# Two-layer transformer encoder with split-precision matmuls and three attention kinds

A Trainium2 kernel in raw Bass, and a series of changes to it. Each change is traced through the code, then its result is given.

Each layer runs 360 weight units, unrolled in Python: projections, output projection, and an up/down MLP, with the attention work spread between the early units. The sync engine streams weights into the eight slots of `raw_ring`, the scalar engine copies each unit into one of four `w_hi` slots, and for most units the vector engine subtracts to get `w_lo`. Activations are kept the same way as a high and a low part in `xt` and `ht`, and the tensor engine adds three products of these parts in PSUM. At the start, `x` is transposed panel by panel, scaled by the `norm1_g` gains on the vector engine, copied to the high part on the scalar engine and subtracted to the low part. Every order between engines is an explicit semaphore wait, whose target is mostly computed by `Place.at` from the layer and the step.

## The inputs

The reference program's inputs, by name, type and shape:

~~~text
x: float32 [1, 256, 2048]
norm1_g: float32 [2, 2048]
w_in: float32 [2, 2048, 4352]
a_qnorm_g: float32 [2, 64]
a_knorm_g: float32 [2, 64]
a_rel_bias: float32 [2, 8, 257]
b_qnorm_g: float32 [2, 64]
b_knorm_g: float32 [2, 64]
b_sinks: float32 [2, 16]
c_qnorm_g: float32 [2, 64]
c_knorm_g: float32 [2, 64]
c_lambda_q1: float32 [2, 64]
c_lambda_k1: float32 [2, 64]
c_lambda_q2: float32 [2, 64]
c_lambda_k2: float32 [2, 64]
c_subln_g: float32 [2, 128]
w_out: float32 [2, 2048, 2048]
norm2_g: float32 [2, 2048]
w_up: float32 [2, 2048, 8192]
w_down: float32 [2, 8192, 2048]
~~~

## The kernel

This version passes the check below. Parts that the changes do not touch are left out, as marked.

~~~python
from contextlib import ExitStack
import concourse.bass as bass
import numpy as np
from concourse import mybir
F32 = mybir.dt.float32
F32R = mybir.dt.float32r
I32 = mybir.dt.int32
ALU = mybir.AluOpType
ACT = mybir.ActivationFunctionType
AX_X = mybir.AxisListType.X
P = 128
D = 2048
SEQ = 256
DEPTH = 2
CHUNK = 64
HD = 64
EPS = 1e-6
MASKED = -8e30
RT = SEQ // P
KT = D // P
IN_W = 4352
D_FF = 4 * D
CW = 512
REL = 128
RB = 2 * REL + 1
EXT = 384
PROJ = [("Cq", 2816, 512), ("Ck", 3328, 512), ("Cv", 3840, 512), ("Bkv", 2560, 256), ("Bq0", 1536, 512),
        ("Bq1", 2048, 512), ("Aq", 0, 512), ("Ak", 512, 512), ("Av", 1024, 512)]
NPROJ = len(PROJ)
UPC = 8
QK = [0, 1, 3, 4, 5, 6, 7]
ROPED = [0, 1, 3, 4, 5]
PU = NPROJ * UPC
PAIRS_CB, PAIRS_A = [6, 7, 2, 3, 4, 5], [0, 1]
OUT = ([(c, k) for c in (0, 1) for k in PAIRS_CB] + [(c, k) for k in PAIRS_A for c in (0, 1)]
       + [(c, k) for c in (2, 3) for k in PAIRS_CB + PAIRS_A])
OUT_LAST = {c: PU + max(i for i, u in enumerate(OUT) if u[0] == c) for c in range(4)}
UP0 = PU + len(OUT)
LOOP0 = UP0 + 32
LOOPS, LOOP_UNITS = 3, 64
DOWN3 = LOOP0 + LOOPS * LOOP_UNITS
UNITS = DOWN3 + 32
AHEAD = 4
RAWS = 8
FIRST_LOADS = 4
CHUNKS = NPROJ + 4 + 48
EVICTIONS = [(CHUNKS - 1) // 2, CHUNKS // 2]
LOOP_EVICTIONS = 6
SUMMED_UNITS = list(range(55, 83, 2))
VECTOR_SPLITS = UNITS - len(SUMMED_UNITS)
POOL_SCALES = {61: 6, 69: 7}
JOBS = 32
PAIRS = JOBS // 2
PAIR_AT = {**{25 + 4 * h: h for h in range(4)}, **{49 + 2 * n: 4 + n for n in range(8)}, **{71 + 2 * n: 12 + n for n in range(4)}}
EXPS = {s + 1: n for s, n in PAIR_AT.items()}
COMBINE = {s + 3: n for s, n in PAIR_AT.items() if n < 4}
WEIGHT = {s + 2: n for s, n in PAIR_AT.items() if n >= 4}
FILLS = 28
PROBS_T = {**{s + 5: n for s, n in PAIR_AT.items() if n < 4},
           **{s + 3 + m: 2 * n - 4 + m for s, n in PAIR_AT.items() if n >= 4 for m in range(2)}}
VALUES = {s + (7 if n < 4 else 5): n for s, n in PAIR_AT.items()}
MIXES = len(VALUES)
POST_C = {46: 0, 56: 1}
T_USE = {**{n + 3: ("x1", 5 + n) for n in range(3)}, 14: ("qk", 0, 0), 15: ("qk", 0, 1), 23: ("qk", 1, 0), 24: ("qk", 1, 1),
# ... lines 65 to 73 left out
T_STEPS = sorted(T_USE)
T_NUMBER = {s: n for n, s in enumerate(T_STEPS)}
T_USES = len(T_STEPS)
T_BEFORE = 6
PANEL_STEPS = [s for s in T_STEPS if T_USE[s][0] != "qk"]
PANEL_NUMBER = {s: n for n, s in enumerate(PANEL_STEPS)}
PANELS = len(PANEL_STEPS)
PANELS_BEFORE = 5
PANEL_OF_MIX = {T_USE[s][1]: n for n, s in enumerate(PANEL_STEPS) if T_USE[s][0] == "mixC"}
FIRST_X2 = min(n for n, s in enumerate(PANEL_STEPS) if T_USE[s][0] == "x2")
NORM_AT = {11: (0, 1), 13: (0, 0), 20: (1, 1), 22: (1, 0), 38: (3, 0), 45: (4, 0), 46: (4, 1), 52: (5, 0), 54: (5, 1),
           58: (6, 0), 60: (6, 1), 66: (7, 0), 68: (7, 1)}
NORMS = list(NORM_AT.values())
ROPES = [(0, 0), (1, 0), (3, 0), (3, 1), (4, 0), (4, 1), (5, 0), (5, 1)]
STATS_AT = {8 * c + 7 + 1: c for c in QK}
EARLY_PANELS = [s for s in PANEL_STEPS if s < UPC]
FIRST_HI = {**{s: [s + 3] for s in range(6)}, 6: [9, 10], 7: [11]}
FIRST_SPLITS = {**{s: [s + 2] for s in range(6)}, 6: [8, 9], 7: [10, 11]}
# ... lines 92 to 95 left out
C_ID, C_MASK, C_MASKB, C_COS, C_SIN, CONSTS = 0, 128, 384, 640, 704, 768
def seen(j):
    return P + (CHUNK if 8 <= j < 24 else 0)
CONST_COS = P
CONST_SIN, CONST_MASK, CONST_MASKB = CONST_COS + 64, CONST_COS + 128, CONST_COS + 132
ON_CHIP = CONST_MASKB + 4
BIG = 3.0e38
def lam_init(layer):
    return 0.8 - 0.6 * float(np.exp(-0.3 * layer))
def vector_splits(n):
    return n - sum(u < n for u in SUMMED_UNITS)
def before(n, parity):
    return (n - 1) // 2 if parity == 0 else n // 2
def encoder(nc, x_in, norm1_g, w_in, a_qnorm_g, a_knorm_g, a_rel_bias, b_qnorm_g, b_knorm_g, b_sinks, c_qnorm_g,
            c_knorm_g, c_lambda_q1, c_lambda_k1, c_lambda_q2, c_lambda_k2, c_subln_g, w_out, norm2_g, w_up, w_down,
            consts, out):
    with ExitStack() as ctx:
        def sb(name, shape, dt=F32):
            return ctx.enter_context(nc.sbuf_tensor(name, shape, dt))
        def sem(name):
            return ctx.enter_context(nc.semaphore(name))
# ... lines 117 to 153 left out
        psum = ctx.enter_context(nc.psum_tensor("psum", [P, 8, CW], F32))
# ... lines 155 to 157 left out
        ext_dram = nc.dram_tensor("ext_bias", (DEPTH, 8, EXT), F32, kind="Internal").ap()
        ident = const[:, 0:P]
        start_banks = [acc[:, n, :] for n in range(4)] + [ps_t[:, :]]
        def banks(n):
            return [acc[:, 2 * (n % 2) + r, :] for r in range(RT)] if n else [psum[:, 6, :], psum[:, 7, :]]
        def up_banks(n):
            return psum[:, 4 * (n % 2):4 * (n % 2) + 4, :]
# ... lines 165 to 199 left out
        h_hi = sem("h_hi")
        h_done = sem("h_done")
        bias_loaded = sem("bias_loaded")
        x_loaded = [sem(f"x_loaded{k}") for k in range(8)]
        ident_loaded, g1_loaded, const_loaded, rows_loaded, misc_loaded, rel_loaded, lam_loaded = (
            sem(f"{n}_loaded") for n in ("ident", "g1", "const", "rows", "misc", "rel", "lam"))
        cos_loaded, gains_loaded = sem("cos_loaded"), sem("gains_loaded")
        rows_t = sem("rows_t")
        lam_dot, lam_exp = sem("lam_dot"), sem("lam_exp")
        ext_ready, ext_stored = sem("ext_ready"), sem("ext_stored")
        cur_ready = sem("cur_ready")
        dve_chain, pool_chain = sem("dve_chain"), sem("pool_chain")
        zeroed = sem("zeroed")
        stored = sem("stored")
        row0_done, row0_out = sem("row0_done"), sem("row0_out")
        H_CHUNKS = 16
        class Place:
            def __init__(self, l, i=None):
                self.l, self.i = l, i
            def at(self, per_layer, n, per_turn=0):
                v = self.l * per_layer + n
                return v if self.i is None else v + self.i * per_turn
            def unit(self, u):
                return self.at(UNITS, u, LOOP_UNITS)
            def evictions(self, chunk):
                p = chunk % 2
                return self.at(EVICTIONS[p], before(chunk, p) + 1, LOOP_EVICTIONS)
        def lo_sum_of(pl, u):
            n = SUMMED_UNITS.index(u)
            return lo_summed[n % 2], 16 * pl.at(len(SUMMED_UNITS) // 2, n // 2 + 1)
        def mlp_steps(first, kinds):
            s, n = first, {UP0: 13, LOOP0: 17, DOWN3: 17 + 36}[first]
            for kind in kinds:
# ... lines 233 to 244 left out
        def layer_steps(eng, l, do_mix, do_mlp):
            pl = Place(l)
            for s in range(UP0):
                do_mix(pl, s)
            for st in mlp_steps(UP0, ["up"]):
                do_mlp(pl, *st)
            for i in range(LOOPS):
                for st in mlp_steps(LOOP0, ["down", "up"]):
                    do_mlp(Place(l, i), *st)
            for st in mlp_steps(DOWN3, ["down"]):
                do_mlp(pl, *st)
        def proj_or_out(s):
            if s < PU:
                return s // UPC, s % UPC, PROJ[s // UPC][2]
            c, k = OUT[s - PU]
            return NPROJ + c, k, CW
        def bcast(ap, shape):
            return ap.to_broadcast(shape)
        def late_chunk(s, part, c, k, lag):
            if part == "up":
                if k == lag and c > 0:
                    return c - 1, (c - 1) + (0 if s < LOOP0 else 4)
                return None
            if c == 0 and k == lag:
                return 3, 3 if s < DOWN3 else 3 + 4 * LOOPS
            return None
        def used(pl, s):
            return pl.l < DEPTH - 1 or s < DOWN3
        def load_x(eng, k):
            cols = slice(k * 2 * P, (k + 1) * 2 * P)
            eng.dma_start(x[:, :, cols], x_in[0, :, cols].rearrange("(r p) n -> p r n", p=P)).then_inc(x_loaded[k], 16)
        block = ctx.enter_context(nc.Block())
        @block.sync
        def _(sp):
            def load(pl, u, w, width, offset, cols):
                if u - RAWS in SUMMED_UNITS:
                    sp.wait_ge(*lo_sum_of(pl, u - RAWS))
                else:
                    sp.wait_ge(split_done, pl.at(VECTOR_SPLITS, vector_splits(u - RAWS + 1) + RAWS, LOOP_UNITS))
                sp.dma_start(raw_ring[:, u % RAWS, :, 0:cols],
                             bass.AP(w.tensor, offset, [[width, P], [P * width, 2], [1, cols]])).then_inc(raw_loaded[u % RAWS], 16)
            def load_proj(pl, u, layer):
                chunk, k, cols = proj_or_out(u % UNITS)
                load(pl, u, w_in, IN_W, layer * (D * IN_W) + (k * 2 * P * IN_W + PROJ[chunk][1]), cols)
            def mix(pl, s):
                u = s + FIRST_LOADS
                if pl.l == 0 and s == 12:
                    sp.dma_start(const[:, CONST_MASK:ON_CHIP], bass.AP(consts.tensor, C_MASK, [[CONSTS, P], [CHUNK, 8], [1, 1]]), allow_slow_non_contiguous=True).then_inc(const_loaded, 16)
                if pl.l == 0 and s < 4:
                    load_x(sp, 4 + s)
# ... lines 295 to 301 left out
                if s == 36:
                    sp.wait_ge(ext_stored, 16)
                    at = pl.l * (8 * EXT) + 1 + CHUNK
                    sp.wait_ge(maxed, pl.at(JOBS, 1))
                    sp.dma_start(bias_t[0:CHUNK, :, CHUNK:SEQ],
                                 bass.AP(ext_dram.tensor, at, [[1, CHUNK], [EXT, 8], [1, SEQ - CHUNK]])).then_inc(bias_loaded, 16)
                    sp.dma_start(bias_t[CHUNK:P, :, :],
                                 bass.AP(ext_dram.tensor, at, [[1, CHUNK], [EXT, 8], [1, SEQ]])).then_inc(bias_loaded, 16)
            def load_up(pl, u, c, k):
                i = 0 if pl.i is None else pl.i
                col = (c + (0 if u < LOOP0 else 4)) * CW + i * (4 * CW)
                load(pl, u, w_up, D_FF, pl.l * (D * D_FF) + k * 2 * P * D_FF + col, CW)
            def load_down(pl, u, c, k, past=False):
                i = 0 if pl.i is None else pl.i
                row = (c // 4 + (2 * LOOPS if past else 0)) * (D_FF // 8) + k * 2 * P
                load(pl, u, w_down, D, pl.l * (D_FF * D) + i * (2 * (D_FF // 8) * D) + (row * D + (c % 4) * CW), CW)
# ... lines 318 to 324 left out
                        load_down(pl, u, 0, n - 4 * UPC)
                    else:
                        load_down(pl, u, 8, n - 4 * UPC)
                else:
                    n = c * 4 + k + FIRST_LOADS
                    if n < 32:
                        load_down(pl, u, n // 4, n % 4, s >= DOWN3)
                    elif s < DOWN3:
                        load_up(pl, u, 0, n - 32)
                    elif pl.l < DEPTH - 1:
                        load_proj(pl, u, pl.l + 1)
            assert DEPTH == 2
            sp.dma_start(rows[R_G1:R_G1 + DEPTH * KT, :], norm1_g.rearrange("l (k p) -> (l k) p", p=P)).then_inc(g1_loaded, 16)
            for u in range(FIRST_LOADS):
                load_x(sp, u)
                load_proj(Place(0), u, 0)
            for l in range(DEPTH):
                layer_steps(sp, l, mix, mlp)
            for c in range(4):
                n = CHUNKS - 4 + c
                if c == 3:
                    sp.wait_ge(row0_out, 1)
                    sp.dma_start(out[0, 0:P, c * CW:(c + 1) * CW], x[:, 0, c * CW:(c + 1) * CW]).then_inc(stored, 16)
                    sp.wait_ge(evicted[n % 2], Place(DEPTH - 1).evictions(n) + 1)
                    sp.dma_start(out[0, P:SEQ, c * CW:(c + 1) * CW], x[:, 1, c * CW:(c + 1) * CW]).then_inc(stored, 16)
                    break
                sp.wait_ge(evicted[n % 2], Place(DEPTH - 1).evictions(n) + 1)
                sp.dma_start(out[0, :, c * CW:(c + 1) * CW].rearrange("(r p) n -> p r n", p=P),
                             x[:, :, c * CW:(c + 1) * CW]).then_inc(stored, 16)
            sp.wait_ge(stored, 16 * 5)
        @block.tensor
        def _(pe):
            def unit_is_split(pl, u):
                if u in SUMMED_UNITS:
                    pe.wait_ge(*lo_sum_of(pl, u))
                else:
                    pe.wait_ge(split_done, pl.at(VECTOR_SPLITS, vector_splits(u + 1) + RAWS, LOOP_UNITS))
            def rows_unit(pl, u, src, kts, chunk, first, last, cols):
                slot, p, bank = u % AHEAD, chunk % 2, banks(chunk)
                if first and chunk:
                    pe.wait_ge(evicted[p], pl.evictions(chunk))
                if first and not chunk:
                    pe.wait_ge(maxed, pl.at(JOBS, 1))
                    pe.wait_ge(pt_copied, pl.at(FILLS, 1))
                pe.wait_ge(hi_ready, pl.unit(u + 1))
                final = pl.l == DEPTH - 1 and u == UNITS - 1
                tiles = [(j, kt, r) for j, kt in enumerate(kts) for r in range(RT)]
                for group in [[t for t in tiles if t[2] == r] for r in range(RT)] if final else [tiles]:
                    for j, kt, r in group:
                        for n, t in enumerate(src):
                            pe.matmul(bank[r][:, 0:cols], t[:, kt, r * P:(r + 1) * P], w_hi[:, slot, j, 0:cols],
                                      start=first and j == 0 and n == 0, stop=False, skip_group_check=True)
                    unit_is_split(pl, u)
                    for j, kt, r in group:
                        mm = pe.matmul(bank[r][:, 0:cols], src[0][:, kt, r * P:(r + 1) * P], w_lo[:, slot, j, 0:cols],
                                       start=False, stop=last and j == 1, skip_group_check=True)
                    if final and r == 0:
                        mm.then_inc(row0_done, 1)
                mm.then_inc(unit_done, 1)
            def up_unit(pl, u, k, chunk):
                slot, p, bank = u % AHEAD, chunk % 2, up_banks(chunk)
                if k == 0:
                    pe.wait_ge(evicted[p], pl.evictions(chunk))
                pe.wait_ge(hi_ready, pl.unit(u + 1))
                tiles = [(2 * k + j, f, slot, j) for j in range(2) for f in range(4)]
                for kt, f, w, j in tiles:
                    both = xt_both[:, kt, :, :].rearrange("p h q -> p (h q)")
                    pe.matmul(bank[:, f, :], w_hi[:, w, j, f * P:(f + 1) * P], both, start=kt == 0, stop=False, skip_group_check=True)
                unit_is_split(pl, u)
                for kt, f, w, j in tiles:
                    mm = pe.matmul(bank[:, f, 0:SEQ], w_lo[:, w, j, f * P:(f + 1) * P], xt[0][:, kt, :], start=False,
                                   stop=kt == KT - 1, skip_group_check=True)
                mm.then_inc(unit_done, 1)
            def warm(n):
                for _ in range(n):
                    pe.transpose(ps_rows[:, 0:P], ident, ident)
            def transposes(blocks, bank=ps_t):
                for n, b in enumerate(blocks):
                    mm = pe.transpose(bank[:, n * P:(n + 1) * P], b, ident)
                mm.then_inc(t_ready, 1)
            def x_panel(k):
                return [x[:, r, kt * P:(kt + 1) * P] for kt in (2 * k, 2 * k + 1) for r in range(RT)]
            def use_t(pl, s):
# ... lines 408 to 419 left out
                else:
                    c = use[1] // 2
                    n = NPROJ + c if use[0] == "x2" else CHUNKS - 4 + c
                    if use[0] == "x1" and c >= 2 and s < PU:
                        pe.wait_ge(evicted[n % 2], pl.at(EVICTIONS[n % 2], 1))
                    else:
                        pe.wait_ge(evicted[n % 2], Place(pl.l).evictions(n) + 1)
                    blocks = x_panel(use[1])
                pe.wait_ge(t_free, pl.at(T_USES, T_BEFORE + T_NUMBER[s]))
                pe.wait_ge(pv_copied, pl.at(MIXES, 1 + sum(v <= s for v in VALUES)))
                transposes(blocks)
            def scores(pl, n):
# ... lines 432 to 443 left out
                for m, h in enumerate(halves):
                    lo = seen(2 * n)
                    pe.matmul(ps_s[m][:, lo:3 * P], q[h, b, P:2 * P], k[h, kb, lo - P:SEQ], start=True, stop=True).then_inc(scored, 1)
            def job_of(f):
                return 2 * f if f < 4 else f + 4
            def transpose_probs(pl, f):
                j = job_of(f)
                if f < 4:
                    pe.wait_ge(combined, pl.at(4, f + 1))
                else:
                    pe.wait_ge(weighted, pl.at(PAIRS - 4, (f - 4) // 2 + 1))
                pe.wait_ge(pt_copied, pl.at(FILLS, f + 1))
                for n in range(3):
                    mm = pe.transpose(ps_p[:, n * P:(n + 1) * P], probs[:, j % 4, n * P:(n + 1) * P], ident)
                mm.then_inc(pt_ready, 1)
            def values(pl, s, n):
                f = n if n < 4 else 2 * n - 4
                chunk = 2 if n < 4 else 3 if n < 12 else 8
                pe.wait_ge(evicted[chunk % 2], pl.evictions(chunk) + 1)
                pe.wait_ge(pt_copied, pl.at(FILLS, f + (2 if n < 4 else 3)))
                pe.wait_ge(pv_copied, pl.at(MIXES, n + 1))
                pe.wait_ge(t_free, pl.at(T_USES, T_BEFORE + sum(t < s for t in T_STEPS)))
                if n < 4:
                    v, t = [v_ca[:, t, n * P:(n + 1) * P] for t in range(RT)], probs_t[:, f % 3, :]
                    pe.matmul(ps_v[:, 0:P], t[:, 0:P], v[0], start=True, stop=True)
                    pe.matmul(ps_v[:, P:2 * P], t[:, P:2 * P], v[0], start=True, stop=False)
                    pe.matmul(ps_v[:, P:2 * P], t[:, 2 * P:3 * P], v[1], start=False, stop=True).then_inc(pv_ready, 1)
                    return
                heads = []
# ... lines 473 to 476 left out
                        v = [v_ca[:, t, (2 * (n - 12) + m) * HD:(2 * (n - 12) + m + 1) * HD] for t in range(RT)]
                    heads.append((ps_v[m * HD:(m + 1) * HD, :], v, probs_t[:, (f + m) % 3, :]))
                for o, v, t in heads:
                    cols = 2 * P if n >= 12 else P + CHUNK
                    pe.matmul(o[:, 0:cols], v[0], t[:, 0:cols], start=True, stop=False, skip_group_check=True)
                for o, v, t in heads:
                    mm = pe.matmul(o[:, P:2 * P], v[1], t[:, 2 * P:3 * P], start=False, stop=True, skip_group_check=True)
                mm.then_inc(pv_ready, 1)
            def mix(pl, s):
                chunk, k, cols = proj_or_out(s)
                if s < PU:
                    if chunk == 0:
                        pe.wait_ge(panel_done, pl.at(PANELS, k + 1))
                    rows_unit(pl, s, xt, (2 * k, 2 * k + 1), chunk, k == 0, k == UPC - 1, cols)
                else:
                    if k >= 6:
                        pe.wait_ge(panel_done, pl.at(PANELS, PANELS_BEFORE + PANEL_OF_MIX[k] + 1))
                    else:
                        pe.wait_ge(pv_copied, pl.at(MIXES, (2 * k + 1 if k >= 2 else 2 * k + 13) + 2))
                    rows_unit(pl, s, ht, (2 * k, 2 * k + 1), chunk, k == PAIRS_CB[0], k == PAIRS_A[1], cols)
                if pl.l == 0 and s < 3:
                    first_panel(2 + s)
                if pl.l == 0 and s == 18:
                    pe.wait_ge(rows_loaded, 16 * 4)
                    pe.transpose(ps_rows[:, 0:ROWS], rows, const[0:ROWS, 0:ROWS]).then_inc(rows_t, 1)
                if s in VALUES:
                    values(pl, s, VALUES[s])
# ... lines 504 to 509 left out
            def mlp(pl, s, part, buf, c, k, n):
                if part == "up":
                    if s < LOOP0 and c == 0:
                        pe.wait_ge(panel_done, pl.at(PANELS, PANELS_BEFORE + FIRST_X2 + k + 1))
                    if s == UP0:
                        pe.wait_ge(maxed, pl.at(JOBS, JOBS + 1))
# ... lines 516 to 520 left out
                else:
                    if k == 0 and c % 4 == 0:
                        done = (4 if s >= DOWN3 else 0) + 2 * (buf + 1) + (8 if s >= DOWN3 else 0)
                        pe.wait_ge(h_done, pl.at(H_CHUNKS, done, 4))
                    rows_unit(pl, s, ht, (8 * buf + 2 * k, 8 * buf + 2 * k + 1), n, k == 0, k == 3, CW)
                if s in T_USE and used(pl, s):
                    use_t(pl, s)
            pe.sem_inc(unit_done, AHEAD)
            pe.wait_ge(zeroed, 1)
            for _ in range(3):
                pe.matmul(ps_rows[:, 0:P], panel[:, 0, 0, 0:P], panel[:, 0, 0, 0:P], start=True, stop=True)
            pe.wait_ge(ident_loaded, 16)
            pe.wait_ge(g1_loaded, 16)
            n_g1 = DEPTH * KT
            pe.transpose(psum[:, 6, 0:n_g1], rows[0:n_g1, :], const[0:n_g1, 0:n_g1]).then_inc(t_ready, 1)
            def first_panel(k):
                pe.wait_ge(x_loaded[k], 16)
                transposes(x_panel(k), start_banks[k])
            warm(6)
            first_panel(0)
            warm(10)
            first_panel(1)
            warm(2)
            for l in range(DEPTH):
                layer_steps(pe, l, mix, mlp)
        @block.scalar
        def _(act):
            def split_hi(pl, u, cols=CW):
                act.wait_ge(raw_loaded[u % RAWS], pl.at(16 * UNITS // RAWS, 16 * (u // RAWS + 1), 16 * LOOP_UNITS // RAWS))
                act.wait_ge(unit_done, pl.unit(u + 1))
                act.copy(w_hi[:, u % AHEAD, :, 0:cols], raw_ring[:, u % RAWS, :, 0:cols]).then_inc(hi_ready, 1)
                if u in SUMMED_UNITS:
                    act.activation(w_lo[:, u % AHEAD, :, :], raw_ring[:, u % RAWS, :, :], ACT.Copy, scale=-1.0).then_inc(lo_negated, 1)
            def hi_of_panel(pl, s, n=None):
                if n is None:
                    n, use, wait = pl.at(PANELS, PANELS_BEFORE + PANEL_NUMBER[s]), T_USE[s], None
                    slot = PANEL_NUMBER[s] % 2
                    act.wait_ge(t_free, pl.at(T_USES, T_BEFORE + T_NUMBER[s] + 1))
                    k = use[1]
                    dst = xt[0] if use[0] in ("x1", "x2") else ht[0]
                else:
                    slot, k, dst = n % 2, n, xt[0]
                    act.wait_ge(t_free, n + 2)
                act.copy(dst[:, 2 * k:2 * k + 2, :], panel[:, slot, :, :]).then_inc(panel_hi, 1)
            def square_x(pl, which, c, count, waits):
                for s, v in waits:
                    act.wait_ge(s, v)
                for r in range(RT):
                    if count is not None or r:
                        act.wait_ge(x_squared, r if count is None else count + r)
                    act.activation(junk, x[:, r, c * CW:(c + 1) * CW], ACT.Square,
                                   accum_out=x_sums[:, which, r, c:c + 1]).then_inc(x_squared, 1)
            def evict_proj(pl, c):
                name, _, cols = PROJ[c]
                p, bank = c % 2, banks(c)
                act.wait_ge(unit_done, pl.unit(8 * c + 8 + AHEAD))
                if c == 0:
                    act.wait_ge(rstd_ready, pl.at(2, 1))
                for r in range(RT):
# ... lines 580 to 589 left out
                    last = act.activation(dst, src, ACT.Copy, scale=scale)
                last.then_inc(evicted[p] if c else first_out, 1)
            def copy_qk(pl, s):
                _, c, r = T_USE[s]
# ... lines 594 to 616 left out
            def copy_values(pl, n):
                act.wait_ge(pv_ready, pl.at(MIXES, n + 1))
                if n < 4:
                    act.copy(mixed[:, :, n * P:(n + 1) * P], ps_v[:, 0:2 * P].rearrange("p (r d) -> p r d", r=RT)).then_inc(pv_copied, 1)
                else:
                    act.copy(ht[0][:, n % 12, :], ps_v[:, 0:SEQ]).then_inc(pair_hi, 1)
# ... lines 623 to 658 left out
            def activations(pl, s, part, c, k, n):
                if part == "up" and k == UPC - 1:
                    act.wait_ge(unit_done, pl.unit(s + 1 + AHEAD))
                    act.copy(mlp_t[c % 2][:, :].rearrange("p (f q) -> p f q", f=4), up_banks(n)[:, :, SEQ:2 * SEQ]).then_inc(lo_out, 1)
                late = late_chunk(s, part, c, k, 1)
                if late is not None:
                    q, count = late
                    act.wait_ge(relu2, pl.at(H_CHUNKS, count + 1, 4))
                    act.copy(ht[0][:, 4 * q:4 * q + 4, :].rearrange("p k n -> p (k n)"), mlp_t[q % 2][:, :]).then_inc(h_hi, 1)
            def mlp(pl, s, part, buf, c, k, n):
                if s - 1 in PANEL_NUMBER and used(pl, s - 1):
# ... lines 670 to 674 left out
                    cc = EXPS_X2[s]
                    square_x(pl, 1, cc, pl.at(16, 8 + 2 * cc), [(evicted[(NPROJ + cc) % 2], pl.evictions(NPROJ + cc) + 1)])
                if s in EXPS_X1_LATE and used(pl, s):
                    cc = EXPS_X1_LATE[s]
                    m = CHUNKS - 4 + cc
                    square_x(pl, 0, cc, pl.at(16, 16 + 2 * cc), [(evicted[m % 2], pl.evictions(m) + 1)])
            def tables():
                act.wait_ge(ext_ready, 1)
                act.dma_start(ext_dram.rearrange("l h n -> (l h) n"), rel_rows[:, 0:EXT]).then_inc(ext_stored, 16)
                act.wait_ge(lam_dot, 1)
                act.activation(lam[:, :], lam[:, :], ACT.Exp).then_inc(lam_exp, 1)
            act.dma_start(const[:, 0:P], consts[:, C_ID:C_ID + P]).then_inc(ident_loaded, 16)
            act.sem_inc(pv_copied, 1)
            start = Place(0)
            for n in range(2):
                hi_of_panel(start, None, n)
                split_hi(start, n)
            split_hi(start, 2)
            for l in range(DEPTH):
                layer_steps(act, l, mix, mlp)
        @block.vector
        def _(dve):
            links = [0]
            def link(ins):
                links[0] += 1
                ins.then_inc(dve_chain, 1)
                dve.wait_ge(dve_chain, links[0])
            def split_lo(pl, u, cols=CW):
                dve.wait_ge(hi_ready, pl.unit(u + 1))
                dve.tensor_tensor(w_lo[:, u % AHEAD, :, 0:cols], raw_ring[:, u % RAWS, :, 0:cols],
                                  w_hi[:, u % AHEAD, :, 0:cols].bitcast(F32), ALU.subtract).then_inc(split_done, 1)
            def panel_v(pl, s, n=None):
                if n is None:
                    use, slot, bank = T_USE[s], PANEL_NUMBER[s] % 2, ps_t[:, :]
                    dve.wait_ge(t_ready, pl.at(T_USES, T_BEFORE + T_NUMBER[s] + 1))
                    if s == PANEL_STEPS[0] and pl.l:
                        dve.wait_ge(cur_ready, pl.l + 1)
                    kind, k, g = use[0], use[1], par[:, 0, :] if pl.l == 0 and s in EARLY_PANELS else cur
                    col = {"x1": G1 if s < PU else G1_NEXT, "x2": G2}.get(kind)
                    if col is not None:
                        gain = g[:, col + 2 * k:col + 2 * k + 2]
                    else:
                        gain = bcast(g[:, SUBLN:SUBLN + 1], [P, 2])
                    dve.wait_ge(panel_done, pl.at(PANELS, PANELS_BEFORE + PANEL_NUMBER[s] - (s != PANEL_STEPS[0])))
                else:
                    slot = n % 2
                    dve.wait_ge(t_ready, n + 2)
                    bank = start_banks[n]
                    gain = par[:, 0, G1 + 2 * n:G1 + 2 * n + 2]
                    if n >= 2:
                        dve.wait_ge(panel_done, n - 1)
                dve.tensor_tensor(panel[:, slot, :, :], bank.rearrange("p (k q) -> p k q", k=2),
                                  gain.unsqueeze(2).to_broadcast([P, 2, SEQ]), ALU.mult).then_inc(t_free, 1)
            def panel_lo(pl, s, n=None):
                if n is None:
                    use, slot = T_USE[s], PANEL_NUMBER[s] % 2
                    dve.wait_ge(panel_hi, pl.at(PANELS, PANELS_BEFORE + PANEL_NUMBER[s] + 1))
                    hi, lo = xt if use[0] in ("x1", "x2") else ht
                    k = use[1]
                else:
                    slot, k, (hi, lo) = n % 2, n, xt
                    dve.wait_ge(panel_hi, n + 1)
                dve.tensor_tensor(lo[:, 2 * k:2 * k + 2, :], panel[:, slot, :, :], hi[:, 2 * k:2 * k + 2, :].bitcast(F32),
                                  ALU.subtract).then_inc(panel_done, 1)
            def row_norm(pl, which):
                dve.wait_ge(x_squared, pl.at(16, 8 if which == 0 else 16))
                tot = small[:, 4, 0:RT]
                total = dve.tensor_reduce(tot, x_sums[:, which, :, :], AX_X, ALU.add)
                if which == 0:
                    total.then_inc(row_total, 1)
                else:
                    link(total)
                    link(dve.tensor_scalar(tot, tot, 1.0 / D, EPS, ALU.mult, ALU.add))
                    dve.reciprocal(rstd[:, 1, :], tot).then_inc(rstd_ready, 1)
            def head_sums(pl, c):
                n = 4 if c == 3 else 16
                if c:
                    dve.wait_ge(evicted[c % 2], pl.evictions(c) + 1)
                else:
                    dve.wait_ge(first_out, pl.l + 1)
                dve.tensor_reduce(small[:, 5, 0:n], head_sq[:, 0:n * HD].rearrange("p (g d) -> p g d", d=HD), AX_X,
                                  ALU.add).then_inc(summed, 1)
# ... lines 757 to 760 left out
                def table(of, first, m):
                    return of[:, t, r, first:first + m].unsqueeze(1).to_broadcast([P, heads, m])
# ... lines 763 to 814 left out
            def copy_probs(pl, f):
                dve.wait_ge(pt_ready, pl.at(FILLS, f + 1))
                dve.tensor_copy(probs_t[:, f % 3, :], ps_p[:, 0:3 * P]).then_inc(pt_copied, 1)
# ... lines 818 to 844 left out
            def pair_lo(pl, n):
                dve.wait_ge(pair_hi, pl.at(PAIRS - 4, n - 3))
                dve.tensor_tensor(ht[1][:, n % 12, :], ps_v[:, 0:SEQ], ht[0][:, n % 12, :].bitcast(F32), ALU.subtract).then_inc(pv_copied, 1)
            def add_out(pl, s):
                c = [c for c in range(4) if OUT_LAST[c] == s][0]
                n, p = NPROJ + c, (NPROJ + c) % 2
                dve.wait_ge(unit_done, pl.unit(s + 1 + AHEAD))
                dve.wait_ge(evicted[p], pl.evictions(n))
                v = x[:, :, c * CW:(c + 1) * CW]
                dve.tensor_tensor(v, acc[:, 2 * p:2 * p + 2, :], v, ALU.add).then_inc(evicted[p], 1)
# ... lines 855 to 916 left out
            def mlp(pl, s, part, buf, c, k, n):
# ... lines 918 to 920 left out
                if s < UNITS - 1 and more:
                    split_lo(pl, s + AHEAD)
                if s == UP0 + 2:
                    row_norm(pl, 1)
                if part == "down" and k == 3:
                    p = n % 2
                    if c == 0:
                        dve.wait_ge(rstd_ready, pl.at(2, 2))
                    final = pl.l == DEPTH - 1 and s == UNITS - 1
                    if not final:
                        dve.wait_ge(unit_done, pl.unit(s + 1 + AHEAD))
                    dve.wait_ge(evicted[p], pl.evictions(n))
                    for r in range(RT):
                        v = x[:, r, (c % 4) * CW:(c % 4 + 1) * CW]
                        if final and r == 0:
                            dve.wait_ge(row0_done, 1)
                        if final and r == 1:
                            last.then_inc(row0_out, 1)
                            dve.wait_ge(unit_done, pl.unit(s + 1 + AHEAD))
                        last = dve.scalar_tensor_tensor(v, acc[:, 2 * p + r, :], rstd[:, 1, r:r + 1], v, ALU.mult, ALU.add)
                    last.then_inc(evicted[p], 1)
                if s == UNITS - 1 and more:
                    split_lo(pl, s + AHEAD)
                if part == "up" and k == UPC - 1:
                    v = mlp_t[c % 2][:, :].rearrange("p (f q) -> p f q", f=4)
                    dve.wait_ge(lo_out, pl.at(H_CHUNKS, (c + 1) + (0 if s < LOOP0 else 4), 4))
                    dve.tensor_tensor(v, up_banks(n)[:, :, 0:SEQ], v, ALU.add).then_inc(evicted[n % 2], 1)
                late = late_chunk(s, part, c, k, 0)
                if late is not None:
                    q, count = late
                    m = n - 1
                    dve.wait_ge(evicted[m % 2], pl.evictions(m) + 1)
                    dve.scalar_tensor_tensor(mlp_t[q % 2][:, :], mlp_t[q % 2][:, :], 0.0, mlp_t[q % 2][:, :], ALU.max,
                                             ALU.mult).then_inc(relu2, 1)
                late = late_chunk(s, part, c, k, 2)
                if late is not None:
# ... lines 957 to 963 left out
            def tables():
                dve.wait_ge(rel_loaded, 16)
                link(dve.tensor_scalar(rel_rows[:, 0:RB], rel_rows[:, 0:RB], 8.0, None, ALU.mult))
                dve.tensor_copy(rel_rows[:, RB:EXT], bcast(rel_rows[:, RB - 1:RB], [DEPTH * 8, EXT - RB])).then_inc(ext_ready, 1)
                dve.wait_ge(lam_loaded, 16 * 4)
                for l in range(DEPTH):
                    for m in range(2):
                        a, b = (lam_in[:, n * P + l * HD:n * P + (l + 1) * HD] for n in (2 * m, 2 * m + 1))
                        last = dve.tensor_tensor_reduce(mixed[:, 1, (2 * l + m) * HD:(2 * l + m + 1) * HD], a, b, 1.0, 0.0,
                                                        ALU.mult, ALU.add, lam[:, 2 * l + m:2 * l + m + 1])
                last.then_inc(lam_dot, 1)
            def parameters():
                dve.wait_ge(rows_t, 1)
                def both(first, n):
                    return ps_rows[:, first:first + DEPTH * n].rearrange("p (l k) -> p l k", l=DEPTH)
                dve.tensor_copy(par[:, :, G2:G2 + KT], both(R_G2, KT))
# ... lines 980 to 989 left out
                for l in range(DEPTH):
                    link(dve.scalar_tensor_tensor(par[:, l, NLAM:NLAM + 1], lam[:, 2 * l + 1:2 * l + 2], -lam_init(l),
                                                  lam[:, 2 * l:2 * l + 1], ALU.add, ALU.subtract))
            dve.sem_inc(split_done, RAWS)
            dve.memset(panel[:, 0, 0, 0:P], 0.0).then_inc(zeroed, 1)
            dve.memset(bias_t[0:CHUNK, :, 0:CHUNK], MASKED)
            dve.memset(par[:, :, ONE:ONE + 1], 1.0)
            dve.wait_ge(t_ready, 1)
            dve.tensor_copy(par[:, :, G1:G1 + KT], psum[:, 6, 0:DEPTH * KT].rearrange("p (l k) -> p l k", l=DEPTH)).then_inc(t_free, 1)
            dve.wait_ge(t_free, 1)
            start = Place(0)
            panel_v(start, None, 0)
            panel_lo(start, None, 0)
            dve.sem_inc(maxed, 1)
            dve.sem_inc(pt_copied, 1)
            panel_v(start, None, 1)
            split_lo(start, 0)
            panel_lo(start, None, 1)
            split_lo(start, 1)
            for l in range(DEPTH):
                layer_steps(dve, l, mix, mlp)
        @block.gpsimd
        def _(pool):
            links = [0]
            def link(ins):
                links[0] += 1
                ins.then_inc(pool_chain, 1)
                pool.wait_ge(pool_chain, links[0])
            def load_rotation():
                pool.dma_start(const[:, CONST_COS:CONST_MASK], consts[:, C_COS:CONSTS]).then_inc(cos_loaded, 16)
                for n, g in enumerate((c_qnorm_g, c_knorm_g, b_knorm_g, b_qnorm_g)):
                    pool.dma_start(gains[:, :, n, :], bass.AP(g.tensor, 0, [[0, P], [HD, DEPTH], [1, HD]])).then_inc(gains_loaded, 16)
            def load_small():
                pool.dma_start(rel_rows[:, 0:RB], a_rel_bias.rearrange("l h n -> (l h) n")).then_inc(rel_loaded, 16)
                for n, g in enumerate((c_lambda_q1, c_lambda_k1, c_lambda_q2, c_lambda_k2)):
                    pool.dma_start(lam_in[:, n * P:(n + 1) * P], bass.AP(g.tensor, 0, [[0, P], [1, P]])).then_inc(lam_loaded, 16)
                for g, row in ((a_qnorm_g, R_AQ), (a_knorm_g, R_AK)):
                    pool.dma_start(rows[row:row + DEPTH, :].rearrange("l (t d) -> l t d", t=2),
                                   bass.AP(g.tensor, 0, [[HD, DEPTH], [0, 2], [1, HD]])).then_inc(rows_loaded, 16)
                pool.dma_start(rows[R_SUB:R_SUB + DEPTH, :], c_subln_g).then_inc(rows_loaded, 16)
                pool.dma_start(rows[R_G2:R_G2 + DEPTH * KT, :], norm2_g.rearrange("l (k p) -> (l k) p", p=P)).then_inc(rows_loaded, 16)
                pool.dma_start(par[:, :, SINK:SINK + 16],
                               bass.AP(b_sinks.tensor, 0, [[0, P], [16, DEPTH], [1, 16]])).then_inc(misc_loaded, 16)
            def rope_tables(l):
                half = HD // 2
                cos, sin = (const[:, k:k + RT * half].rearrange("p (r d) -> p r d", r=RT) for k in (CONST_COS, CONST_SIN))
                for t in range(4):
                    for lo in (0, half):
                        own = gains[:, l, t, lo:lo + half].unsqueeze(1).to_broadcast([P, RT, half])
                        other = gains[:, l, t, half - lo:HD - lo].unsqueeze(1).to_broadcast([P, RT, half])
                        pool.tensor_tensor(rope_c[:, t, :, lo:lo + half], cos, own, ALU.mult)
                        last = pool.tensor_tensor(rope_s[:, t, :, lo:lo + half], sin, other, ALU.mult)
                link(last)
                pool.sem_inc(rope_ready, 1)
            def rsqrt(dst, sq, n, scale, row=0):
                v = small[:, row, 0:n]
                link(pool.tensor_scalar(v, sq, scale, EPS, ALU.mult, ALU.add))
                return pool.tensor_tensor(dst, v, minus_half[:, 0:n], ALU.pow)
            def head_scale(l, c):
                n = 4 if c == 3 else 16
                pool.wait_ge(summed, Place(l).at(len(QK), QK.index(c) + 1))
                rsqrt(small[:, 8, 0:n], small[:, 5, 0:n], n, 1.0 / HD).then_inc(head_rstd, 1)
            def chunk(l, c):
# ... lines 1053 to 1060 left out
                def table(rope, r, lo, m):
                    return rope[:, t, r, lo:lo + m].unsqueeze(1).to_broadcast([P, heads, m])
# ... lines 1063 to 1096 left out
_INS = ["x", "norm1_g", "w_in", "a_qnorm_g", "a_knorm_g", "a_rel_bias", "b_qnorm_g", "b_knorm_g", "b_sinks", "c_qnorm_g",
# ... lines 1098 to 1113 left out
def kernel(**inputs):
# ... lines 1115 to 1118 left out
    for name in _INS + ["consts"]:
        a = np.ascontiguousarray(_constants() if name == "consts" else inputs[name])
        arrays[f"in_{name}_dram"] = a
        args.append(nc.dram_tensor(f"in_{name}_dram", a.shape, mybir.dt.from_np(a.dtype), kind="ExternalInput").ap())
    args.append(nc.dram_tensor("out_0_dram", (1, SEQ, D), F32, kind="ExternalOutput").ap())
# ... lines 1124 to 1127 left out
~~~

## The check

Each version is built for the chip and then run in the instruction-level simulator with its race detector on. The run must end, and the outputs must be finite and agree with the reference within bounds. A version can fail by a data race (a PSUM bank conflict among them), a semaphore race, a deadlock, NaN or inf, wrong values, a read of memory that it has not written, or a refusal by the build. The simulator fills memory that was never written with NaN and refuses most reads of bytes that still belong to an earlier tile.

## Change 1, to the kernel above

This one passes the check and is taken as given; some later changes start from it.

~~~diff
--- before.py
+++ after.py
@@ -359,6 +359,21 @@
                     pe.wait_ge(*lo_sum_of(pl, u))
                 else:
                     pe.wait_ge(split_done, pl.at(VECTOR_SPLITS, vector_splits(u + 1) + RAWS, LOOP_UNITS))
+            def first_unit(bank, kts):
+                def rows(n, t, w, start):
+                    for r in range(RT):
+                        mm = pe.matmul(bank[r][:, :], xt[t][:, kts[n], r * P:(r + 1) * P], w[:, 0, n, :], start=start, stop=False,
+                                       skip_group_check=True)
+                    return mm
+                rows(0, 0, w_hi, True)
+                pe.wait_ge(hi_ready, 1)
+                rows(1, 0, w_hi, False)
+                pe.wait_ge(panel_done, 1)
+                rows(0, 1, w_hi, False)
+                rows(1, 1, w_hi, False)
+                unit_is_split(Place(0), 0)
+                rows(0, 0, w_lo, False)
+                rows(1, 0, w_lo, False).then_inc(unit_done, 1)
             def rows_unit(pl, u, src, kts, chunk, first, last, cols):
                 slot, p, bank = u % AHEAD, chunk % 2, banks(chunk)
                 if first and chunk:
~~~

## Change 2, on top of change 1

~~~diff
--- before.py
+++ after.py
@@ -209,7 +209,7 @@
         ext_ready, ext_stored = sem("ext_ready"), sem("ext_stored")
         cur_ready = sem("cur_ready")
         dve_chain, pool_chain = sem("dve_chain"), sem("pool_chain")
-        zeroed = sem("zeroed")
+        zeroed, half_ready = sem("zeroed"), sem("half_ready")
         stored = sem("stored")
         row0_done, row0_out = sem("row0_done"), sem("row0_out")
         H_CHUNKS = 16
@@ -334,7 +334,6 @@
                     elif pl.l < DEPTH - 1:
                         load_proj(pl, u, pl.l + 1)
             assert DEPTH == 2
-            sp.dma_start(rows[R_G1:R_G1 + DEPTH * KT, :], norm1_g.rearrange("l (k p) -> (l k) p", p=P)).then_inc(g1_loaded, 16)
             for u in range(FIRST_LOADS):
                 load_x(sp, u)
                 load_proj(Place(0), u, 0)
@@ -501,7 +500,8 @@
                 chunk, k, cols = proj_or_out(s)
                 if s < PU:
                     if chunk == 0:
-                        pe.wait_ge(panel_done, pl.at(PANELS, k + 1))
+                        if pl.l or k:
+                            pe.wait_ge(panel_done, pl.at(PANELS, k + 1))
                     rows_unit(pl, s, xt, (2 * k, 2 * k + 1), chunk, k == 0, k == UPC - 1, cols)
                 else:
                     if k >= 6:
@@ -551,9 +551,9 @@
             def first_panel(k):
                 pe.wait_ge(x_loaded[k], 16)
                 transposes(x_panel(k), start_banks[k])
-            warm(6)
+            warm(4)
             first_panel(0)
-            warm(10)
+            warm(8)
             first_panel(1)
             warm(2)
             for l in range(DEPTH):
@@ -699,11 +699,15 @@
                 act.wait_ge(lam_dot, 1)
                 act.activation(lam[:, :], lam[:, :], ACT.Exp).then_inc(lam_exp, 1)
             act.dma_start(const[:, 0:P], consts[:, C_ID:C_ID + P]).then_inc(ident_loaded, 16)
+            act.dma_start(rows[R_G1:R_G1 + DEPTH * KT, :], norm1_g.rearrange("l (k p) -> (l k) p", p=P)).then_inc(g1_loaded, 16)
             act.sem_inc(pv_copied, 1)
             start = Place(0)
-            for n in range(2):
-                hi_of_panel(start, None, n)
-                split_hi(start, n)
+            act.wait_ge(raw_loaded[0], 16)
+            act.copy(w_hi[:, 0, 0, :], raw_ring[:, 0, 0, :]).then_inc(half_ready, 1)
+            hi_of_panel(start, None, 0)
+            act.copy(w_hi[:, 0, 1, :], raw_ring[:, 0, 1, :]).then_inc(hi_ready, 1)
+            hi_of_panel(start, None, 1)
+            split_hi(start, 1)
             split_hi(start, 2)
             for l in range(DEPTH):
                 layer_steps(act, l, mix, mlp)
@@ -1014,9 +1018,10 @@
             dve.wait_ge(t_free, 1)
             start = Place(0)
             panel_v(start, None, 0)
-            panel_lo(start, None, 0)
             dve.sem_inc(maxed, 1)
             dve.sem_inc(pt_copied, 1)
+            dve.wait_ge(half_ready, 1)
+            panel_lo(start, None, 0)
             panel_v(start, None, 1)
             split_lo(start, 0)
             panel_lo(start, None, 1)
~~~

The change moves the `norm1_g` load to the scalar engine, copies `w_hi` slot 0 in halves, drops the first `panel_done` wait in `mix`, reorders `panel_lo` and shortens `warm`. Two things are to be checked: whether `rows_unit` reads `xt[1]` for unit 0 only after `panel_lo` has written it, and whether `hi_ready` at 1 covers both halves of `w_hi` slot 0 for `rows_unit`.

In `mix` the wait on `panel_done` now stands under `if pl.l or k:`, so layer 0's unit 0 enters `rows_unit` without it. The waits left are `maxed` and `pt_copied` at 1, which the vector engine raises ahead of `panel_lo(start, None, 0)`, and `hi_ready` at 1. `src` is `xt`, so the loop over `t` reads `xt[1]` in the second matmul. `panel_lo` writes `xt[1][:, 0:2, :]` and signals it by `panel_done` alone. `unit_is_split` comes only after all the `w_hi` matmuls. No wait orders the read of `xt[1]` behind its write.

`hi_ready` reaches 1 by `act.copy(w_hi[:, 0, 1, :], ...)`. The copy of half 0 and the `xt[0]` copy stand before it in the scalar engine's strict FIFO queue, so both weight halves are covered.

Once `panel_hi` is 1, the scalar engine goes on to that second half while the vector engine begins `panel_lo`. The two run side by side, so `hi_ready` can release the tensor engine while `xt[1]` is still being written: a data race.

Verdict: it fails with a data race.

Result: the version failed with a data race.

~~~text
RaceCondition: Single-core race (core 0)
READ(xt) without proper synchronization with prior op WRITE(xt) which is DVE instruction #6, but this READ is only synchronized with DVE instructions through #5.
Prior Instruction I-16963 : DVE TensorTensor wait:S[panel_hi]>=1 out=[dt.float32r@xt_set+256:[[8192, 128], [512, 2], [1, 256]]] in=[dt.float32@panel_set:[[1024, 128], [1, 512]], dt.float32@xt_set:[[8192, 128], [512, 2], [1, 256]]] op=AluOpType.subtract  update:S[panel_done]++1
Current Instruction I-1558 :  PE Matmult out=[dt.float32@psum_set+3072:[[4096, 128], [1, 512]]] in=[dt.float32r@w_hi_set:[[4096, 128], [1, 512]], dt.float32r@xt_set+256:[[8192, 128], [1, 128]]] start_tensor_calc=False stop_tensor_calc=False tile_size=(128, 128) tile_position=(0, 0) 
~~~

## Change 3, on top of change 1

~~~diff
--- before.py
+++ after.py
@@ -209,7 +209,7 @@
         ext_ready, ext_stored = sem("ext_ready"), sem("ext_stored")
         cur_ready = sem("cur_ready")
         dve_chain, pool_chain = sem("dve_chain"), sem("pool_chain")
-        zeroed = sem("zeroed")
+        zeroed, half_ready = sem("zeroed"), sem("half_ready")
         stored = sem("stored")
         row0_done, row0_out = sem("row0_done"), sem("row0_out")
         H_CHUNKS = 16
@@ -334,7 +334,6 @@
                     elif pl.l < DEPTH - 1:
                         load_proj(pl, u, pl.l + 1)
             assert DEPTH == 2
-            sp.dma_start(rows[R_G1:R_G1 + DEPTH * KT, :], norm1_g.rearrange("l (k p) -> (l k) p", p=P)).then_inc(g1_loaded, 16)
             for u in range(FIRST_LOADS):
                 load_x(sp, u)
                 load_proj(Place(0), u, 0)
@@ -381,6 +380,11 @@
                 if first and not chunk:
                     pe.wait_ge(maxed, pl.at(JOBS, 1))
                     pe.wait_ge(pt_copied, pl.at(FILLS, 1))
+                if pl.l == 0 and u == 0:
+                    pe.wait_ge(half_ready, 1)
+                    pe.wait_ge(panel_hi, 1)
+                    first_unit(bank, kts)
+                    return
                 pe.wait_ge(hi_ready, pl.unit(u + 1))
                 final = pl.l == DEPTH - 1 and u == UNITS - 1
                 tiles = [(j, kt, r) for j, kt in enumerate(kts) for r in range(RT)]
@@ -501,7 +505,8 @@
                 chunk, k, cols = proj_or_out(s)
                 if s < PU:
                     if chunk == 0:
-                        pe.wait_ge(panel_done, pl.at(PANELS, k + 1))
+                        if pl.l or k:
+                            pe.wait_ge(panel_done, pl.at(PANELS, k + 1))
                     rows_unit(pl, s, xt, (2 * k, 2 * k + 1), chunk, k == 0, k == UPC - 1, cols)
                 else:
                     if k >= 6:
@@ -699,11 +704,15 @@
                 act.wait_ge(lam_dot, 1)
                 act.activation(lam[:, :], lam[:, :], ACT.Exp).then_inc(lam_exp, 1)
             act.dma_start(const[:, 0:P], consts[:, C_ID:C_ID + P]).then_inc(ident_loaded, 16)
+            act.dma_start(rows[R_G1:R_G1 + DEPTH * KT, :], norm1_g.rearrange("l (k p) -> (l k) p", p=P)).then_inc(g1_loaded, 16)
             act.sem_inc(pv_copied, 1)
             start = Place(0)
-            for n in range(2):
-                hi_of_panel(start, None, n)
-                split_hi(start, n)
+            act.wait_ge(raw_loaded[0], 16)
+            act.copy(w_hi[:, 0, 0, :], raw_ring[:, 0, 0, :]).then_inc(half_ready, 1)
+            hi_of_panel(start, None, 0)
+            act.copy(w_hi[:, 0, 1, :], raw_ring[:, 0, 1, :]).then_inc(hi_ready, 1)
+            hi_of_panel(start, None, 1)
+            split_hi(start, 1)
             split_hi(start, 2)
             for l in range(DEPTH):
                 layer_steps(act, l, mix, mlp)
@@ -1014,9 +1023,9 @@
             dve.wait_ge(t_free, 1)
             start = Place(0)
             panel_v(start, None, 0)
-            panel_lo(start, None, 0)
             dve.sem_inc(maxed, 1)
             dve.sem_inc(pt_copied, 1)
+            panel_lo(start, None, 0)
             panel_v(start, None, 1)
             split_lo(start, 0)
             panel_lo(start, None, 1)
~~~

The change issues layer 0's unit 0 through `first_unit`, copies `w_hi` slot 0 in halves, moves the `norm1_g` load to the scalar engine and raises `maxed` and `pt_copied` before `panel_lo`. Two things are to be checked: whether each `first_unit` read of `w_hi`, `xt[0]` and `xt[1]` follows its write through a wait, and whether `split_lo` reads `w_hi` slot 0 after both copies.

`rows_unit` waits for `half_ready` and `panel_hi` at 1 before it calls `first_unit`. The first comes from the copy into `w_hi[:, 0, 0, :]`, the second from `hi_of_panel(start, None, 0)`, which writes `xt[0][:, 0:2, :]`; `rows(0, 0, w_hi, True)` reads just these. `pe.wait_ge(hi_ready, 1)` precedes the use of `w_hi[:, 0, 1, :]`, and `pe.wait_ge(panel_done, 1)` precedes both reads of `xt[1]`, which `panel_lo` writes. For `w_lo`, `unit_is_split` awaits `split_done` at 1 + 8 = 9: the seed of 8 and `split_lo(start, 0)`. Bank 6 is free, since `dve.sem_inc(maxed, 1)` still follows `dve.wait_ge(t_free, 1)`, raised by the copy that read the gains there. Every read follows its write.

`split_lo(start, 0)` waits for `hi_ready` at 1, attached to the copy of half 1. The copy of half 0 stands earlier in the same queue, and the Trainium skill's page "PSUM — Partial Sum Buffer" states that ScalarE's queue is strict FIFO. Both halves are written before the subtraction.

Verdict: it passes the check.

Result: the version passed the check.

## Change 4, on top of change 3

~~~diff
--- before.py
+++ after.py
@@ -556,9 +556,9 @@
             def first_panel(k):
                 pe.wait_ge(x_loaded[k], 16)
                 transposes(x_panel(k), start_banks[k])
-            warm(6)
+            warm(4)
             first_panel(0)
-            warm(10)
+            warm(8)
             first_panel(1)
             warm(2)
             for l in range(DEPTH):
@@ -1025,6 +1025,7 @@
             panel_v(start, None, 0)
             dve.sem_inc(maxed, 1)
             dve.sem_inc(pt_copied, 1)
+            dve.wait_ge(half_ready, 1)
             panel_lo(start, None, 0)
             panel_v(start, None, 1)
             split_lo(start, 0)
~~~

The change shortens the first two `warm` runs by two transposes each and makes the vector engine wait on `half_ready` before its first `panel_lo`. Two things are to be checked: whether `half_ready` reaches 1 without needing any vector instruction placed behind that wait, and whether no later instruction depends on how many transposes `warm` writes to `ps_rows`.

`half_ready` is raised by `act.copy(w_hi[:, 0, 0, :], raw_ring[:, 0, 0, :])`, which waits only for `raw_loaded[0]` at 16. That comes from the sync engine's `load_proj(Place(0), 0, 0)`. Its wait is `split_done` at `vector_splits(-7) + RAWS`, which is -7 + 8 = 1, and `dve.sem_inc(split_done, RAWS)` at the head of the vector program has already given 8. On the scalar engine, two DMA starts and `act.sem_inc(pv_copied, 1)` stand before the copy, and none of them waits. Nothing behind the new vector wait is needed, so the wait ends.

`warm` issues `pe.transpose(ps_rows[:, 0:P], ident, ident)` with no `then_inc`. Each pass writes the same values to the same columns, so four or eight passes leave what six or ten left. In the printed code `t_ready` is raised only in `transposes` and by the gains transpose, and `first_panel` waits on `x_loaded[k]`. The printed reader of `ps_rows`, `parameters`, waits for `rows_t`, raised by a later transpose into `ps_rows[:, 0:ROWS]`. No count or value depends on the number of passes.

Verdict: it passes the check.

Result: the version passed the check.

## Change 5, on top of change 3

~~~diff
--- before.py
+++ after.py
@@ -209,7 +209,7 @@
         ext_ready, ext_stored = sem("ext_ready"), sem("ext_stored")
         cur_ready = sem("cur_ready")
         dve_chain, pool_chain = sem("dve_chain"), sem("pool_chain")
-        zeroed, half_ready = sem("zeroed"), sem("half_ready")
+        zeroed, half_ready, half_done, half_out = sem("zeroed"), sem("half_ready"), sem("half_done"), sem("half_out")
         stored = sem("stored")
         row0_done, row0_out = sem("row0_done"), sem("row0_out")
         H_CHUNKS = 16
@@ -344,8 +344,10 @@
                 if c == 3:
                     sp.wait_ge(row0_out, 1)
                     sp.dma_start(out[0, 0:P, c * CW:(c + 1) * CW], x[:, 0, c * CW:(c + 1) * CW]).then_inc(stored, 16)
+                    sp.wait_ge(half_out, 1)
+                    sp.dma_start(out[0, P:SEQ, D - CW:D - CW // 2], x[:, 1, D - CW:D - CW // 2]).then_inc(stored, 16)
                     sp.wait_ge(evicted[n % 2], Place(DEPTH - 1).evictions(n) + 1)
-                    sp.dma_start(out[0, P:SEQ, c * CW:(c + 1) * CW], x[:, 1, c * CW:(c + 1) * CW]).then_inc(stored, 16)
+                    sp.dma_start(out[0, P:SEQ, D - CW // 2:D], x[:, 1, D - CW // 2:D]).then_inc(stored, 16)
                     break
                 sp.wait_ge(evicted[n % 2], Place(DEPTH - 1).evictions(n) + 1)
                 sp.dma_start(out[0, :, c * CW:(c + 1) * CW].rearrange("(r p) n -> p r n", p=P),
@@ -373,6 +375,19 @@
                 unit_is_split(Place(0), 0)
                 rows(0, 0, w_lo, False)
                 rows(1, 0, w_lo, False).then_inc(unit_done, 1)
+            def last_unit(pl, u, src, bank, kts):
+                slot = u % AHEAD
+                for r, first, cols, done in ((0, 0, CW, row0_done), (1, 0, CW // 2, half_done), (1, CW // 2, CW // 2, unit_done)):
+                    c = slice(first, first + cols)
+                    for j, kt in enumerate(kts):
+                        for t in src:
+                            pe.matmul(bank[r][:, c], t[:, kt, r * P:(r + 1) * P], w_hi[:, slot, j, c], start=False, stop=False,
+                                      skip_group_check=True)
+                    unit_is_split(pl, u)
+                    for j, kt in enumerate(kts):
+                        mm = pe.matmul(bank[r][:, c], src[0][:, kt, r * P:(r + 1) * P], w_lo[:, slot, j, c], start=False, stop=j == 1,
+                                       skip_group_check=True)
+                    mm.then_inc(done, 1)
             def rows_unit(pl, u, src, kts, chunk, first, last, cols):
                 slot, p, bank = u % AHEAD, chunk % 2, banks(chunk)
                 if first and chunk:
@@ -386,19 +401,18 @@
                     first_unit(bank, kts)
                     return
                 pe.wait_ge(hi_ready, pl.unit(u + 1))
-                final = pl.l == DEPTH - 1 and u == UNITS - 1
+                if pl.l == DEPTH - 1 and u == UNITS - 1:
+                    last_unit(pl, u, src, bank, kts)
+                    return
                 tiles = [(j, kt, r) for j, kt in enumerate(kts) for r in range(RT)]
-                for group in [[t for t in tiles if t[2] == r] for r in range(RT)] if final else [tiles]:
-                    for j, kt, r in group:
-                        for n, t in enumerate(src):
-                            pe.matmul(bank[r][:, 0:cols], t[:, kt, r * P:(r + 1) * P], w_hi[:, slot, j, 0:cols],
-                                      start=first and j == 0 and n == 0, stop=False, skip_group_check=True)
-                    unit_is_split(pl, u)
-                    for j, kt, r in group:
-                        mm = pe.matmul(bank[r][:, 0:cols], src[0][:, kt, r * P:(r + 1) * P], w_lo[:, slot, j, 0:cols],
-                                       start=False, stop=last and j == 1, skip_group_check=True)
-                    if final and r == 0:
-                        mm.then_inc(row0_done, 1)
+                for j, kt, r in tiles:
+                    for n, t in enumerate(src):
+                        pe.matmul(bank[r][:, 0:cols], t[:, kt, r * P:(r + 1) * P], w_hi[:, slot, j, 0:cols],
+                                  start=first and j == 0 and n == 0, stop=False, skip_group_check=True)
+                unit_is_split(pl, u)
+                for j, kt, r in tiles:
+                    mm = pe.matmul(bank[r][:, 0:cols], src[0][:, kt, r * P:(r + 1) * P], w_lo[:, slot, j, 0:cols],
+                                   start=False, stop=last and j == 1, skip_group_check=True)
                 mm.then_inc(unit_done, 1)
             def up_unit(pl, u, k, chunk):
                 slot, p, bank = u % AHEAD, chunk % 2, up_banks(chunk)
@@ -556,9 +570,9 @@
             def first_panel(k):
                 pe.wait_ge(x_loaded[k], 16)
                 transposes(x_panel(k), start_banks[k])
-            warm(6)
+            warm(4)
             first_panel(0)
-            warm(10)
+            warm(8)
             first_panel(1)
             warm(2)
             for l in range(DEPTH):
@@ -954,13 +968,16 @@
                     if not final:
                         dve.wait_ge(unit_done, pl.unit(s + 1 + AHEAD))
                     dve.wait_ge(evicted[p], pl.evictions(n))
+                    if final:
+                        for r, first, cols, done, out_of in ((0, 0, CW, (row0_done, 1), row0_out), (1, 0, CW // 2, (half_done, 1), half_out),
+                                                             (1, CW // 2, CW // 2, (unit_done, pl.unit(s + 1 + AHEAD)), evicted[p])):
+                            dve.wait_ge(*done)
+                            v = x[:, r, 3 * CW + first:3 * CW + first + cols]
+                            dve.scalar_tensor_tensor(v, acc[:, 2 * p + r, first:first + cols], rstd[:, 1, r:r + 1], v, ALU.mult,
+                                                     ALU.add).then_inc(out_of, 1)
+                        return
                     for r in range(RT):
                         v = x[:, r, (c % 4) * CW:(c % 4 + 1) * CW]
-                        if final and r == 0:
-                            dve.wait_ge(row0_done, 1)
-                        if final and r == 1:
-                            last.then_inc(row0_out, 1)
-                            dve.wait_ge(unit_done, pl.unit(s + 1 + AHEAD))
                         last = dve.scalar_tensor_tensor(v, acc[:, 2 * p + r, :], rstd[:, 1, r:r + 1], v, ALU.mult, ALU.add)
                     last.then_inc(evicted[p], 1)
                 if s == UNITS - 1 and more:
@@ -1025,6 +1042,7 @@
             panel_v(start, None, 0)
             dve.sem_inc(maxed, 1)
             dve.sem_inc(pt_copied, 1)
+            dve.wait_ge(half_ready, 1)
             panel_lo(start, None, 0)
             panel_v(start, None, 1)
             split_lo(start, 0)
~~~

The change computes, evicts and stores the last unit's second row tile in two column halves through `last_unit`, `half_done` and `half_out`, shortens `warm` and adds a vector wait on `half_ready`. Two things are to be checked: whether the final wait on `stored` covers every output DMA issued, and whether the vector read after `half_done` is kept apart from `last_unit`'s remaining writes to that PSUM bank.

Chunks 0 to 2 of the final loop store with one DMA each, and chunk 3 now with three, each adding 16: 6 × 16 = 96. `sp.wait_ge(stored, 16 * 5)` still asks for 80, so the wait can pass with one DMA's 16 outstanding. This is a fault, but it lies at the end of the sync program, behind `half_out`; the vector read that raises `half_out` is met first.

`last_unit` handles row tile 1 in two groups, columns 0 to 255 and 256 to 511, both in `bank[1]`. That is 512 fp32 values, 2048 bytes, one PSUM bank. The first group's last matmul raises `half_done`; six more matmuls then write `bank[1][:, 256:512]`. The vector engine waits for `half_done` at 1, and for no later matmul, before it reads `acc[:, 2 * p + 1, 0:256]`, the same bank on the same partitions.

`unit_done`, which the last of those six raises, is awaited only for the third part. The Trainium skill's page "PSUM — Partial Sum Buffer" says that disjoint columns of one bank and quadrant still collide. Read and writes are unordered: a bank conflict.

Verdict: it fails with a data race.

Result: the version failed with a data race.

~~~text
PsumBankConflict: PSUM bank conflict (core 0): DVE READ(psum) and the earlier PE WRITE(psum) both use PSUM bank 3, partitions 0-31, and nothing orders them: the earlier instruction is PE instruction #10353 and engine DVE is only synchronized with PE instructions through #10347. Two engines may not access one 2048-byte PSUM bank within the same 32-partition quadrant at the same time, reads included and whether or not their bytes overlap (here partitions 0-127 on PE and 0-127 on DVE): the bank is one single-ported RAM per partition and the hardware does not arbitrate. On trn2 the NEFF runs to completion and NRT reports TRAINIUM_NC_ERROR_TYPE_PSUM_COLLISION (NRT_EXEC_COMPLETED_WITH_ERR, code 1004), a colliding read can return corrupted data and a colliding Activation or DVE write is mostly dropped; measured for every pairing of a PE write, an Activation read or write and a DVE read or write in one block, clean across quadrants and across banks. Order the two with a semaphore wait, or put them on different banks. (neuron-cc's scheduler fences such pairs, in a pass concourse does not run; Tile serializes the accesses to each PSUM bank.)
[cut]
~~~
